# A change to a kernel

A Trainium2 kernel in Tile. Each change is traced through the code before it is run; then its result is given, and at the end why.

## The inputs

From the reference program:

~~~python
D_MODEL = 2048
BATCH = 1
SEQ = 128
DEPTH = 1
DEC_BATCH = 1
DEC_SEQ = 512
PAST_LEN = 128
GRID_W = 64
D_MIX = D_MODEL
D_A = D_MIX // 2
HEAD_A = 64
N_HEADS_A = D_A // HEAD_A
D_B = D_MIX - D_A
N_GROUPS_B = 8
HEAD_B = D_B // N_GROUPS_B
CHUNK = 128
DECAY_LORA = 64
A_LORA = 64
GATE_LORA = 160
C_SHIFT = 3 * D_A + DECAY_LORA + A_LORA + GATE_LORA
P_IN = C_SHIFT + 2 * D_B
D_FF = -(-8 * D_MODEL // (3 * 256)) * 256
RMS_EPS = 1e-6
GN_EPS = HEAD_A * 1e-5
LN_EPS = 1e-5
F32 = jnp.float32
kernel_name = 'hymba_rwkv7_gmlp_flow_step'
_drawn_inputs = setup_inputs
def setup_inputs(seed: int = 0) -> dict:
    key = jax.random.key(seed)
    ks = jax.random.split(key, 32)
    nrm = lambda k, shape, s: jax.random.normal(k, shape, F32) * s
    L = DEPTH
    return {
        'x_prompt': nrm(ks[0], (BATCH, SEQ, D_MODEL), 1.0),
        'x_sample': nrm(ks[1], (DEC_BATCH, DEC_SEQ, D_MODEL), 1.0),
        'state_rwkv': nrm(ks[2], (DEC_BATCH, DEPTH, 2, N_HEADS_A, HEAD_A, HEAD_A), 1.0),
        'c': nrm(ks[3], (DEC_BATCH, D_MODEL), 1.0),
        'c_ctx': nrm(ks[4], (D_MODEL,), 1.0),
        'w_mod': nrm(ks[5], (L, D_MODEL, 6 * D_MODEL), 0.5 * D_MODEL ** -0.5),
        'b_mod': nrm(ks[6], (L, 6 * D_MODEL), 0.02),
        'norm1_g': 1.0 + nrm(ks[7], (L, D_MODEL), 0.05),
        'w_in': nrm(ks[8], (L, D_MODEL, P_IN), D_MODEL ** -0.5),
        'mu_shift': jax.random.uniform(ks[9], (L, 4, C_SHIFT), F32, 0.0, 0.5),
        'w0': jax.random.uniform(ks[10], (L, 2, D_A), F32, -4.0, 1.0),
        'w2': nrm(ks[11], (L, 2, DECAY_LORA, D_A), 0.5 * DECAY_LORA ** -0.5),
        'a0': nrm(ks[12], (L, 2, D_A), 0.5),
        'a2': nrm(ks[13], (L, 2, A_LORA, D_A), 0.5 * A_LORA ** -0.5),
        'g2': nrm(ks[14], (L, GATE_LORA, D_A), GATE_LORA ** -0.5),
        'k_k': 0.85 + nrm(ks[15], (L, D_A), 0.05),
        'k_a': 1.0 + nrm(ks[16], (L, D_A), 0.05),
        'r_k': nrm(ks[17], (L, N_HEADS_A, HEAD_A), 0.1),
        'gn_w': 1.0 + nrm(ks[18], (L, N_HEADS_A, HEAD_A), 0.05),
        'gn_b': nrm(ks[19], (L, N_HEADS_A, HEAD_A), 0.02),
        'gmlp_ln_g': 1.0 + nrm(ks[20], (L, N_GROUPS_B, HEAD_B), 0.05),
        'gmlp_ln_b': nrm(ks[21], (L, N_GROUPS_B, HEAD_B), 0.02),
        'w_spatial': nrm(ks[22], (L, N_GROUPS_B, CHUNK, CHUNK), CHUNK ** -0.5),
        'b_spatial': 1.0 + nrm(ks[23], (L, N_GROUPS_B, CHUNK), 0.05),
        'w_out': nrm(ks[24], (L, D_MIX, D_MODEL), D_MIX ** -0.5),
        'norm2_g': 1.0 + nrm(ks[25], (L, D_MODEL), 0.05),
        'w_ffn_gate': nrm(ks[26], (L, D_MODEL, D_FF), D_MODEL ** -0.5),
        'w_ffn_up': nrm(ks[27], (L, D_MODEL, D_FF), D_MODEL ** -0.5),
        'w_ffn_down': nrm(ks[28], (L, D_FF, D_MODEL), D_FF ** -0.5),
        'final_norm_g': 1.0 + nrm(ks[29], (D_MODEL,), 0.05),
    }
def setup_inputs(seed=0):
    import zlib
    import numpy as np
    out = dict(_drawn_inputs(seed))
    spreads = {}
    factors = {'gn_w': 7.082,
     'gn_b': 21.765,
     'gmlp_ln_g': 7.976,
     'gmlp_ln_b': 31.368,
     'b_spatial': 7.773,
     'norm2_g': 4.023}
    for name, (base, spread) in spreads.items():
        noise = np.random.default_rng([zlib.crc32(name.encode()), seed]).standard_normal(out[name].shape)
        drawn = base * np.exp(spread * noise) if base else spread * noise
        out[name] = __import__('jax').numpy.asarray(drawn.astype(out[name].dtype))
    for name, factor in factors.items():
        out[name] = (out[name] * factor).astype(out[name].dtype)
    return out
~~~

## The kernel

This version passes the check below. Parts that the changes do not touch are left out, as marked.

~~~python
import itertools
import math
from contextlib import ExitStack
import concourse.bass as bass
import concourse.tile as tile
from concourse import mybir
from concourse.masks import make_identity
from concourse._compat import with_exitstack
F32 = mybir.dt.float32
F32R = mybir.dt.float32r
BF16 = mybir.dt.bfloat16
AF = mybir.ActivationFunctionType
# ... lines 13 to 16 left out
P = 128
D = 2048
KB = D // P
T = 640
NT = T // P
HALF = T // 2
# ... lines 23 to 31 left out
DFF = 5632
NFF = DFF // P
# ... lines 34 to 78 left out
F_R, F_G, F_X, F_Z, F_T, REC = 0, 128, 256, 384, 512, 576
# ... lines 80 to 118 left out
    def __init__(self, pool, bufs=1):
        self.pool, self.bufs, self.past = pool, bufs, {}
    def tile(self, shape, dtype, name, tag=None, bufs=None):
        kw = dict(tag=tag) if tag else {}
        t = self.pool.tile(shape, dtype, name=name, **kw, **({"bufs": bufs} if bufs else {}))
        old = self.past.setdefault(tag or name, [])
        old.append(t.tensor.name)
        if len(old) > (bufs or self.bufs):
            PRED[t.tensor.name] = old[-1 - (bufs or self.bufs)]
        return t
# ... lines 129 to 137 left out
        self.pool, self.tag, self.bufs, self.live = pool, tag, bufs, []
# ... lines 139 to 142 left out
    def tile(self, shape, dtype, name):
        assert self.free()
        t = self.pool.tile(shape, dtype, tag=self.tag, name=name, bufs=self.bufs)
        self.live.append([t, False])
        return t
# ... lines 148 to 161 left out
    def tile(self, shape, dtype, name):
        tag = self.idle.pop(0)
        t = self.pool.tile(shape, dtype, tag=tag, name=name)
        self.busy[id(t)] = tag, t
        return t
# ... lines 167 to 172 left out
        self.rest, self.of = rest, {tag: pool for pool, tags in homes for tag in tags.split()}
    def tile(self, shape, dtype, name, tag=None, **kw):
        t = dict(tag=tag) if tag else {}
        return self.of.get(tag or name, self.rest).tile(shape, dtype, name=name, **t, **kw)
# ... lines 177 to 270 left out
def flow_step(ctx: ExitStack, tc, x_prompt, x_sample, state_rwkv, c, c_ctx, w_mod, b_mod,
# ... lines 272 to 285 left out
    dp = ctx.enter_context(tc.tile_pool(name="dram", bufs=1, space=DRAM))
# ... lines 287 to 318 left out
    d_op = dp.tile([NFF // 2, 7, P, HALF], F32, name="d_op")
    d_os = dp.tile([NFF // 2, 3, P, 2, HALF], F32, name="d_os")
# ... lines 321 to 351 left out
    def chain(made):
        for a, b in zip(made, made[1:]):
            tc.add_manual_dep(b.ins, a.ins.name, mybir.DependencyInfo(
                mybir.DependencyClass.NoSync, mybir.DependencyReason.DATA), reason="chain")
# ... lines 356 to 367 left out
    with ExitStack() as ph:
# ... lines 369 to 474 left out
        def products(kbs):
            n, first, last = len(kbs), kbs[0] == 0, kbs[-1] == KB - 1
            for b, col in enumerate(FIRST):
# ... lines 478 to 482 left out
                for hf in range(2):
                    dst = early[b][:, HALF * hf:HALF * hf + HALF]
                    if b in KEEP:
                        if first:
                            kept[b, hf] = pe.tile([P, HALF], F32, tag="kept", name="kept", bufs=4)
                        win(kept[b, hf], kbs, hi, lo, hf, first, last)
                        if last:
                            S.copy(dst, kept[b, hf])
                    else:
                        ps = pe.tile([P, HALF], F32, tag="big", name="big", bufs=2)
                        win(ps, kbs, hi, lo, hf, True, True)
                        if first:
                            S.copy(dst, ps)
                        else:
                            V.tensor_add(dst, ps, dst)
# ... lines 498 to 506 left out
        mods = lambda kbs: itertools.chain(modulation(1, kbs), modulation(0, kbs))
# ... lines 508 to 519 left out
        for before, kbs in zip(SEGS, SEGS[1:]):
# ... lines 521 to 553 left out
    for (dst, a, n) in ((slice(0, 24), C_MU, 24), (slice(24, 26), C_MU2, 2), (slice(26, 27), C_MU3, 1)):
        V.tensor_add(c0c[:, dst], prm[:, a:a + n], prm[:, a + n:a + 2 * n])
        V.tensor_add(c0l[:, dst], prm[:, a + 2 * n:a + 3 * n], prm[:, a + 3 * n:a + 4 * n])
# ... lines 557 to 609 left out
    def shifted(dst, pr, b, n=P):
        dst, pr = dst[:n, :], pr[:n, :]
        for (lo, hi, v) in SEG:
            yield oS.activation(dst[:, lo:hi], pr[:, lo:hi], AF.Copy, scale=(c0c if v else c0l)[:n, b:b + 1])
        def add(o, i, m):
            return oV.scalar_tensor_tensor(out=o, in0=i, scalar=mucol(m, b)[:n, :], in1=o, op0=ALU.mult, op1=ALU.add)
        d3, q3 = v3(dst), v3(pr)
        yield add(d3[:, :, 1:CH], q3[:, :, 0:CH - 1], 0)
        yield add(d3[:, :, 0:CH - 1], q3[:, :, 1:CH], 1)
        yield add(dst[:, 576:577], pr[:, 575:576], 0)
        yield add(dst[:, 575:576], pr[:, 576:577], 1)
        yield add(dst[:, CH:LAT], pr[:, 0:LAT - CH], 2)
        yield add(dst[:, 0:LAT - CH], pr[:, CH:LAT], 3)
# ... lines 623 to 645 left out
    def turned(src, dst, name):
        for (t0, t1) in ((0, 4), (4, 5)):
            yield slots.free
            ps = slots.tile([P, 4, P], F32, name)
            yield [oT.transpose(ps[:, t - t0, :], src[:, t * P:(t + 1) * P], ident) for t in range(t0, t1)]
            yield oS.copy(dst[:, t0:t1, :], ps[:, 0:t1 - t0, :])
# ... lines 652 to 670 left out
    def take_k(pr, p, read):
# ... lines 672 to 678 left out
        sq = bk.tile([P, T], F32, tag="t1", name="sqk", bufs=2)
# ... lines 680 to 687 left out
        rb = bp.tile([P, NT, 2, CH], F32, tag="t2", name="rb", bufs=1)
# ... lines 689 to 698 left out
        for d in range(2):
            rev = (lambda ap: ap[:, :, ::-1]) if d else (lambda ap: ap)
            last = 0 if d else CH - 1
            sg = bk.tile([P, T], F32, tag="t1", name="sg", bufs=2)
            tha = bp.tile([P, T], F32, tag="t3", name="tha", bufs=1)
            for hf in range(2):
                s = slice(HALF * hf, HALF * hf + HALF)
                for h, dst in enumerate((sg, tha)):
# ... lines 707 to 711 left out
                    yield oS.activation(dst[:, s], ps, AF.Tanh, scale=0.5, bias=w0h[:, c:c + 1])
# ... lines 713 to 715 left out
            L = bp.tile([P, T], F32, tag="t2", name="L", bufs=1)
# ... lines 717 to 720 left out
            gam = bk.tile([P, T], F32, tag="t1", name="gam", bufs=2)
# ... lines 722 to 735 left out
            f = fs if d == 0 else bk.tile([P, T], F32, tag="t1", name="f", bufs=2)
# ... lines 737 to 801 left out
    def turned_x(p, d, X):
        for (c0, c1) in ((0, 4), (4, 8), (8, NCH)):
# ... lines 804 to 810 left out
            dst = d_S[p, :, d, c0:c1, F_X:F_X + P]
            yield oQ.dma_start(dst[:, :, 0:CH], XT[:, 0:c1 - c0, 0:CH])
            for h in range(2):
                yield oQ.dma_start(dst[hsl(h), :, CH:P], XT[osl(h), 0:c1 - c0, CH:P])
# ... lines 815 to 877 left out
    def take_gu(uu, g, read):
# ... lines 879 to 883 left out
        for (t0, t1) in ((0, 4), (4, 5)):
            yield slots.free
            ps = slots.tile([P, 4, P], F32, "psp")
            yield [oT.matmul(ps[:, t - t0, :], vt[:, t, :], wspT, start=True, stop=True) for t in range(t0, t1)]
            yield oV.tensor_tensor(out=sp[:, t0:t1, :], in0=ps[:, 0:t1 - t0, :],
                                  in1=bsp.unsqueeze(1).to_broadcast([P, t1 - t0, P]), op=ALU.add)
# ... lines 890 to 1031 left out
    parts, praw, ended = {}, [], {}
# ... lines 1033 to 1049 left out
    def parted():
        for n in range(N0, len(pieces)):
# ... lines 1052 to 1060 left out
            parts[n] = hi, lo
    def wides():
        for n in range(N0, len(pieces)):
            b, q = pieces[n]
            yield lambda: n in parts
            hi, lo = parts.pop(n)
# ... lines 1067 to 1097 left out
    big, slots = Ring(Kept(pb), "big", 3), Slots(Kept(pk), "g", 4)
    with tc.manual_schedule(engines={getattr(mybir.EngineType, e) for e in ("PE", "DVE", "Activation", "Pool", "SP")}):
# ... lines 1100 to 1102 left out
        plan.add(parted(), lambda: 1 if len(parts) < 1 else 6)
# ... lines 1104 to 1123 left out
    xau, xal = (xax.enter_context(tc.tile_pool(name=n, bufs=1, side="right")) for n in ("xau", "xal"))
    class xap:
        @staticmethod
        def tile(shape, dtype, tag, name):
            pool = xau if tag in UPPER else xal
            return pool.tile(shape, dtype, tag=tag, name=name)
    UPPER = [f"x1_{m}" for m in range(6)] + ["rs2"]
    x1T = [xap.tile([P, T], F32, tag=f"x1_{m}", name="x1T") for m in reversed(range(KB))][::-1]
    rsp = xap
# ... lines 1133 to 1164 left out
    def add_out(m, halves, hf=None):
        for (lo, hi, v) in ((0, HALF, 0), (HALF, LAT, 0), (LAT, T, 1)):
            if hf is not None and lo // HALF != hf:
                continue
            dst = x1T[m][:, lo:hi]
            o = HALF * (lo // HALF)
            V.scalar_tensor_tensor(out=dst, in0=halves[lo // HALF][:, lo - o:hi - o], scalar=modc[2][:, m, v:v + 1],
                                   in1=dst, op0=ALU.mult, op1=ALU.add)
    with ExitStack() as ph:
# ... lines 1174 to 1178 left out
        py = ph.enter_context(tc.tile_pool(name="py", bufs=1, space=PSUM))
# ... lines 1180 to 1326 left out
        def finish(p):
# ... lines 1328 to 1377 left out
            for (a, b) in hv:
# ... lines 1379 to 1382 left out
                        TE.matmul(ps[hsl(h), cc - a, :], u.Y[hsl(h), 1, cc, :], I2[hsl(h), :], start=True, stop=True)
                dst = v3(bv)[:, a:b, :]
                V.scalar_tensor_tensor(out=dst, in0=ps, scalar=prm[:, C_GW + p:C_GW + p + 1],
                                       in1=dst, op0=ALU.mult, op1=ALU.add)
            for hf in range(2):
                yield
                s = slice(HALF * hf, HALF * hf + HALF)
                ps = po.tile([P, HALF], F32, tag="g", name="pG2")
                four = ((g2h[:, 0, :], gh), (g2h[:, 0, :], gl), (g2l, gh), (g2h[:, 1, :], gq))
                for i, (l, r) in enumerate(four):
                    TE.matmul(ps, l, r[:, s], start=i == 0, stop=i == 3)
                V.scalar_tensor_tensor(out=bv[:, s], in0=bv[:, s], scalar=gb2[:, p:p + 1],
                                       in1=ps, op0=ALU.add, op1=ALU.mult)
            nc.sync.dma_start(d_o[p], bv)
            dump(f"o{p}", bv)
        def wout_b():
            for q in range(2):
                for kb in range(8 + 4 * q, 12 + 4 * q):
                    o_load(kb)
                    yield 0.1
                for m in range(KB):
                    if q == 0:
                        xc = x1T[m].rearrange("p (t n) -> p t n", n=P)
                        for t0, src in ((0, x_sample[0]), (4, x_prompt[0])):
                            n = src.shape[0] // P
                            load = nc.sync.dma_start(xc[:, t0:t0 + n, :],
                                                     src[:, m * P:(m + 1) * P].rearrange("(q t) c -> t q c", t=P))
                            behind(load, done_m[m - 3, 0] if m >= 4 else ended[len(pieces) - 4 + m].made)
                    for n, c in enumerate(wout(m, q)):
                        if q == 0 and n in (2, 6):
                            t0, t1 = ((0, 4), (4, 5))[n // 4]
                            ps = po.tile([P, 4, P], F32, tag="g", name="pxT")
                            for t in range(t0, t1):
                                TE.transpose(ps[:, t - t0, :], xc[:, t, :], ident)
                            S.copy(xc[:, t0:t1, :], ps[:, 0:t1 - t0, :])
                            yield 0.4
                        yield c
        load_s0(0)
        load_s0(1)
        for _ in range(4):
            load_next()
        m3 = Mixer()
        m3.add(wout_b(), 0.8 + 16 * 7.2)
        m3.run(4.0 + 8.0)
        for _ in range(NREC - 4):
            load_next()
        act, ends, nxt, gate = [], [], 0, gates()
        hops = OFF * (NPAIR - 1) + 26
        for hop in range(hops):
            for x in list(ends):
                if next(x[1], 0) == 0:
                    ends.remove(x)
            if hop >= 10:
                next(gate, None)
            if hop == OFF * nxt and nxt < NPAIR:
                act.append((nxt, recur(nxt)))
                nxt += 1
            for p, gen in sorted(act, key=lambda x: 2 - (hop - OFF * x[0]) % 3):
                if next(gen, None) is None:
                    act.remove((p, gen))
                    ends.append((p, finish(p)))
            m3.run(m3.left / (hops - hop - WTAIL))
        assert not act
        for kb in range(ends[0][0]):
            o_load(kb)
        while ends:
            for x in list(ends):
                if next(x[1], 0) == 0:
                    ends.remove(x)
                    o_load(x[0])
            m3.run(1.2)
        m3.drain()
    cbx.close()
    xcx, xdx, gux = ExitStack(), ExitStack(), ExitStack()
    dh = ctx.enter_context(tc.tile_pool(name="dh", bufs=1))
    gu = gux.enter_context(tc.tile_pool(name="gu", bufs=2))
    xdp = xdx.enter_context(tc.tile_pool(name="xdp", bufs=1))
    X = {}
    t1, t2 = slice(0, HALF), slice(HALF, T)
    PORD = (1, 2, 3, 7, 5, 6, 4)
# ... lines 1463 to 1469 stand in the diff
            x = xap.tile([P, 2, HALF], F32R, tag=SPARE[3 * (m - 4) + (3, 7, 6).index(i)], name="xo")
        else:
            k = m if i in (3, 6, 7) else j
            x = xpool(i, k).tile([P, 2, HALF], F32R, tag=f"xo{i}_{k}", name="xo")
        S.copy(x[:, 0, :], src)
        V.tensor_sub(x[:, 1, :], src, x[:, 0, :].bitcast(F32))
        X[i, j] = x
    rs = rsp.tile([P, T], F32, tag="rs2", name="rs2")
    def first_half(j):
        for kb in (j, j + 8):
            x = x1T[kb]
            G.tensor_tensor(out=x[:, t1], in0=x[:, t1], in1=rs[:, t1], op=ALU.mult)
            V.tensor_scalar(x[:, t1], x[:, t1], modc[4][:, kb, 0:1], modc[3][:, kb, 0:1], op0=ALU.mult, op1=ALU.add)
# ... lines 1483 to 1489 stand in the diff
            for w, k0 in ((w_ffn_gate, 0), (w_ffn_gate, 8), (w_ffn_up, 0), (w_ffn_up, 8)):
                pool, bufs = (gus[0], RAWB) if gus else (st, 3)
                raw = pool.tile([P, 4, P], F32, tag="raw", name="raw", bufs=bufs)
                f, r0 = ORDER[n], (k0 + 4 * q) * P
                nc.sync.dma_start(raw, w[0, r0:r0 + 512, f * P:f * P + P].rearrange("(k p) n -> p k n", p=P))
                PW.append(raw)
                yield
    first = load_plain()
    turn4 = itertools.cycle(range(4))
    def parts(raw, nk=4):
        pool, kw = (gus[-1], dict(bufs=1)) if gus and next(turn4) == 3 else (st, {})
        hi = pool.tile([P, 4, P], F32R, tag="hi", name="hi", **kw)
        lo = pool.tile([P, 4, P], F32R, tag="lo", name="lo", **kw)
        S.copy(hi[:, 0:nk], raw[:, 0:nk])
        V.tensor_sub(lo[:, 0:nk], raw[:, 0:nk], hi[:, 0:nk].bitcast(F32))
        return hi, lo
    with ExitStack() as ph:
        np_ = ph.enter_context(tc.tile_pool(name="np", bufs=2))
        pss = ph.enter_context(tc.tile_pool(name="pss", bufs=1, space=PSUM))
        pb2 = ph.enter_context(tc.tile_pool(name="pb2", bufs=2, space=PSUM))
        ones = np_.tile([P, P], F32, name="ones", bufs=1)
        V.memset(ones, 1.0)
        V.tensor_scalar_add(modc[4], modc[4], 1.0)
        V.tensor_tensor(out=modc[4], in0=modc[4],
                        in1=prm[:, C_N2:C_N2 + KB].unsqueeze(2).to_broadcast([P, KB, 2]), op=ALU.mult)
        ss = [pss.tile([P, HALF], F32, name=f"ss{hf}") for hf in range(2)]
        sqs = []
        def stats():
            hf, m, sq = sqs.pop(0)
            TE.matmul(ss[hf], ones, sq, start=(m == 0), stop=(m == KB - 1))
            if m == KB - 1:
                s = slice(HALF * hf, HALF * hf + HALF)
                V.tensor_scalar(rs[:, s], ss[hf], 1.0 / D, RMS_EPS, op0=ALU.mult, op1=ALU.add)
                S.activation(rs[:, s], rs[:, s], AF.Sqrt)
                V.reciprocal(rs[:, s], rs[:, s])
        def fetched_w():
            for n in range(4 * KB):
                raw = st.tile([P, 4, P], F32, tag="raw", name="raw", bufs=3)
                m, q = divmod(n % (2 * KB), 2)
                nc.sync.dma_start(raw, w_out[0, 4 * q * P:(4 * q + 4) * P, m * P:(m + 1) * P].rearrange("(k p) n -> p k n", p=P))
                pool, kw = (np_, dict(bufs=1)) if n % 4 == 3 else (st, {})
                hi = pool.tile([P, 4, P], F32R, tag="hi", name="hi", **kw)
                lo = pool.tile([P, 4, P], F32R, tag="lo", name="lo", **kw)
                S.copy(hi, raw)
                V.tensor_sub(lo, raw, hi.bitcast(F32))
                yield hi, lo
        pieces_w = fetched_w()
        soon = [next(pieces_w) for _ in range(2)]
        for hf in range(2):
            s = slice(HALF * hf, HALF * hf + HALF)
            for m in range(KB):
                pool = pbig if m % 2 == 0 else pb2
                ps = pool.tile([P, HALF], F32, tag="big", name="big")
                for q in range(2):
                    hi, lo = soon.pop(0)
                    soon.extend(itertools.islice(pieces_w, 1))
                    for k in range(4):
                        kb = 4 * q + k
                        TE.matmul(ps, hi[:, k, :], o_hi[kb][:, s], start=(kb == 0), stop=False)
                        TE.matmul(ps, hi[:, k, :], o_lo[kb][:, s], start=False, stop=False)
                        TE.matmul(ps, lo[:, k, :], o_hi[kb][:, s], start=False, stop=(kb == 7))
                if hf and m == KB - 1:
                    for _ in range(3):
                        next(first)
                if len(sqs) > hf:
                    stats()
                add_out(m, [ps, ps], hf)
                nc.sync.dma_start(d_x1[m][:, s], x1T[m][:, s])
                sq = np_.tile([P, HALF], F32, tag="sq2", name="sq2", bufs=3)
                S.activation(sq, x1T[m][:, s], AF.Square)
                sqs.append((hf, m, sq))
                if hf and m % 2:
                    first_half(m // 2)
        for _ in range(2):
            READY.append(parts(PW.pop(0)))
        while sqs:
            stats()
    obx.close()
    xcp = xcx.enter_context(tc.tile_pool(name="xcp", bufs=1, side="right"))
    def second_half(j):
        for kb, i in ((j, 5), (j + 8, 4)):
            x = x1T[kb]
            V.tensor_tensor(out=x[:, t2], in0=x[:, t2], in1=rs[:, t2], op=ALU.mult)
            for (lo, hi, v) in ((HALF, LAT, 0), (LAT, T, 1)):
                S.activation(x[:, lo:hi], x[:, lo:hi], AF.Identity, scale=modc[4][:, kb, v:v + 1],
                             bias=modc[3][:, kb, v:v + 1])
            operand(i, j, x[:, t2])
    def sums(j):
        a11, a21, a12, a22 = x1T[j][:, t1], x1T[j][:, t2], x1T[j + 8][:, t1], x1T[j + 8][:, t2]
        s3 = gu.tile([P, HALF], F32, tag="s3", name="s3")
        V.tensor_sub(s3, a11, a21)
        operand(7, j, s3)
        V.tensor_add(a21, a21, a22)
        V.tensor_sub(a11, a21, a11)
        operand(6, j, a11)
        V.tensor_sub(a12, a12, a11)
        operand(3, j, a12)
    pP = ctx.enter_context(tc.tile_pool(name="pP", bufs=8, space=PSUM))
    hooks, lag = [], [LAG]
    def tick():
        while len(hooks) > lag[0]:
            hooks.pop(0)()
    def combined(out, a, b, nk=4):
        for o, p, q in zip(out, a, b):
            G.tensor_tensor(out=o[:, 0:nk], in0=p[:, 0:nk], in1=q[:, 0:nk], op=ALU.subtract)
    CP, DONE = {}, {}
    def plain(e):
        n, q, hs = PLAIN[e]
        for u in range(2):
            for b in range(2):
                hi, lo = READY.pop(0)
                next(loads, None)
# ... lines 1602 to 1608 stand in the diff
                    ps, i = CP[n, u, h], ((1, 2), (5, 4))[h][b]
                    for k in range(4):
                        xk = X[i, 4 * q + k]
                        m = DONE.get((n, u, h), 0)
                        DONE[n, u, h] = m + 3
                        TE.matmul(ps, hi[:, k, :], xk[:, 0, :], start=m == 0, stop=False)
                        TE.matmul(ps, hi[:, k, :], xk[:, 1, :], start=False, stop=False)
# ... lines 1616 to 1627 stand in the diff
        for j in range(4, 8):
            second_half(j)
        plain(2)
        plain(3)
        for j in range(4):
            second_half(j)
        for j in JORD[:2]:
            sums(j)
        for n in range(2):
            plain_out(n, 0)
        plain(4)
        plain(5)
        for j in JORD[2:4]:
            sums(j)
        plain(6)
        for j in JORD[4:]:
# ... lines 1644 to 1652 stand in the diff
    def seven(b11, b12, b21, b22, x, hook, nk=4, bank=fresh, last=True, then=()):
        def combine(out, a, b):
            combined(out, a, b, nk)
        t3 = [st.tile([P, 4, P], F32, tag="raw", name="t3", bufs=3) for _ in b11]
        combine(t3, b22, b12)
        combine(b12, b12, b11)
        src = {1: b11, 2: b21, 3: b22, 7: t3, 5: b12, 6: b22, 4: b21}
        order = [raw for i in PORD for raw in src[i]]
        order, ready = order[len(ahead):], ahead[:]
        ahead.clear()
        while len(ready) < 2:
            ready.append(parts(order.pop(0), nk))
        then = list(then)
        for o, i in enumerate(PORD):
            ps, filled = bank(i)
            nq = len(b11)
            for q in range(nq):
                hi, lo = ready.pop(0)
                if order:
                    ready.append(parts(order.pop(0), nk))
                elif then:
                    step = then.pop(0)
                    ahead.append(parts(WD[step], CHK[steps[step[0]][0]]))
                for k in range(nk):
                    xk = x(i, 4 * q + k)
                    f, l = q == 0 and k == 0 and not filled, q == nq - 1 and k == nk - 1 and last
                    TE.matmul(ps, hi[:, k, :], xk[:, 0, :], start=f, stop=False)
                    TE.matmul(ps, hi[:, k, :], xk[:, 1, :], start=False, stop=False)
                    TE.matmul(ps, lo[:, k, :], xk[:, 0, :], start=False, stop=l)
            if i == 3:
                combine(b22, b22, b12)
                combine(b21, b21, b22)
            if last:
                hooks.append(lambda o=o, ps=ps: hook(o, ps))
            tick()
            yield o
    tags = lambda *js: itertools.cycle([f"x1_{j}" for j in js])
    wtags, stags, ctags = tags(13, 2, 11, 10, 4, 3, 12, 5, 14, 15), tags(8, 1, 0, 9), tags(6, 7, 0, 8)
    starts = [sum(CHK[:c]) for c in range(len(CHK))]
    steps = [(c, n) for c in range(len(CHK)) for n in (range(8) if c % 2 == 0 else range(7, -1, -1))]
    WD, XD = {}, {}
    def load_down(s):
        if s < len(steps):
            c, n = steps[s]
            for b, r, m in (("11", 0, 0), ("21", 1, 0), ("22", 1, 1), ("12", 0, 1)):
                raw = xap.tile([P, 4, P], F32, tag=next(wtags), name="rawd")
                r0 = (starts[c] + r * NFF // 2) * P
                nc.sync.dma_start(raw[:, 0:CHK[c], :], w_ffn_down[
                    0, r0:r0 + CHK[c] * P, (2 * n + m) * P:(2 * n + m + 1) * P].rearrange("(k p) n -> p k n", p=P))
                WD[s, b] = raw
                yield
    SPLIT = (3, 5, 4)
    def load_ops(c):
        got = {}
        new = lambda i, k: xpool(i, k).tile([P, 2, HALF], F32R, tag=f"xo{i}_{k}", name="xd")
        def direct(i):
            for k in range(CHK[c]):
                XD[i, k] = x = new(i, k)
                nc.sync.dma_start(x.bitcast(F32), d_os[starts[c] + k, SPLIT.index(i)])
        def load(i):
            for k in range(0, CHK[c], 2):
                n = min(2, CHK[c] - k)
                t = xap.tile([P, 2, HALF], F32, tag=next(stags), name="opd")
                nc.sync.dma_start(t[:, 0:n, :], d_op[starts[c] + k:starts[c] + k + n, i - 1].rearrange("k p t -> p k t"))
                got.setdefault(i, []).append((k, n, t))
        def part(i):
            for k, n, t in got[i]:
                for q in range(n):
                    XD[i, k + q] = x = new(i, k + q)
                    S.copy(x[:, 0, :], t[:, q, :])
                    (G if (k + q) in POOLK else V).tensor_tensor(out=x[:, 1, :], in0=t[:, q, :],
                                                               in1=x[:, 0, :].bitcast(F32), op=ALU.subtract)
        load(1)
        load(2)
        yield
        part(1)
        load(7)
        yield
        part(2)
        direct(3)
        load(6)
        yield
        part(7)
        yield
        direct(5)
        part(6)
        yield
        direct(4)
        yield
    ops = iter(())
    AT, BT = (2, 4, 6), (0, 1)
    WB = {}
    def load_w(n):
        if n < NFF:
            f = ORDER[n]
            for b, w, k0 in (("11", w_ffn_gate, 0), ("21", w_ffn_gate, 8), ("22", w_ffn_up, 8), ("12", w_ffn_up, 0)):
                for q in range(2):
                    raw = gu.tile([P, 4, P], F32, tag="raw", name="raw", bufs=RAWB)
                    r0 = (k0 + 4 * q) * P
# ... lines 1752 to 1758 stand in the diff
    def stores(p):
        a, b = acts
        a11, a21, a12, a22 = a[:, t1], a[:, t2], b[:, t1], b[:, t2]
        s3 = gu.tile([P, HALF], F32, tag="s3", name="s3", bufs=2)
        put = lambda i, src: nc.sync.dma_start(d_op[p, i - 1], src)
        G.tensor_tensor(out=s3, in0=a11, in1=a21, op=ALU.subtract)
        put(7, s3)
        G.tensor_tensor(out=a21, in0=a21, in1=a22, op=ALU.add)
        whole.append((p, 4, a22))
        G.tensor_tensor(out=a11, in0=a21, in1=a11, op=ALU.subtract)
        put(6, a11)
        whole.append((p, 5, a21))
        G.tensor_tensor(out=a12, in0=a12, in1=a11, op=ALU.subtract)
        whole.append((p, 3, a12))
        acts.clear()
    whole = []
    def part(n=1):
        while whole and n:
            n -= 1
            p, i, src = whole.pop(0)
            hi = gu.tile([P, HALF], F32R, tag="sp", name="sp", bufs=3)
            lo = src.bitcast(F32R)
            tc.keep_in_program_order(S.copy(hi, src))
            V.tensor_sub(lo, src, hi.bitcast(F32))
            for k, x in enumerate((hi, lo)):
                nc.sync.dma_start(d_os[p, SPLIT.index(i), :, k], x.bitcast(F32))
    tmp = lambda tag: gu.tile([P, HALF], F32, tag=tag, name=tag, bufs=1)
    class Gate:
        def __init__(self, f):
            self.f, self.ps = f, {}
        def __call__(self, o, p):
            f, ps = self.f, self.ps
            ps[PORD[o]] = p
            if o < 3:
                part()
            if o == 1:
                self.c = xap.tile([P, 2, HALF], F32, tag=f"x1_{(14, 5)[f % 2]}", name="c")
                self.pa = tmp("pa")
                S.copy(self.pa, ps[1])
                V.tensor_add(self.c[:, 0, :], ps[2], self.pa)
            elif o == 4:
                self.act = act = (gu.tile([P, T], F32, tag="act3", name="act", bufs=1) if f % 3 == 2 else
                                  xap.tile([P, T], F32, tag=f"x1_{6 + f % 3}", name="act"))
                S.copy(act[:, t2], ps[5])
                V.tensor_add(act[:, t1], ps[3], act[:, t2])
            elif o == 5:
                act = self.act
                self.pq = pq = tmp("pq")
                V.tensor_add(pq, ps[6], self.pa)
                V.tensor_add(act[:, t1], act[:, t1], pq)
                V.tensor_add(pq, ps[7], pq)
                V.tensor_add(act[:, t2], act[:, t2], pq)
            elif o == 6:
                c, act = self.c, self.act
                V.tensor_add(c[:, 1, :], ps[4], self.pq)
                S.activation(c, c, AF.Silu)
                V.tensor_mul(act, act, c.rearrange("p h t -> p (h t)"))
                acts.append(act)
                for i, h in (((1, t1),), ((2, t1),))[f % 2]:
                    nc.sync.dma_start(d_op[f // 2, i - 1], act[:, h])
                if f % 2:
# ... lines 1820 to 1826 stand in the diff
            if o == 2:
                loads = itertools.chain(loads, load_w(f + 2))
            if o > 2:
                next(loads, None)
                next(loads, None)
            if f == NFF - 1:
                if o == 1:
                    ops = load_ops(0)
                    next(ops)
                if o in AT:
                    next(ops)
                if o > 3:
                    next(dloads)
    for _ in range(2):
        next(dloads)
    while hooks:
        hooks.pop(0)()
    part(3)
    xdx.close()
    gux.close()
    dn = ctx.enter_context(tc.tile_pool(name="dn", bufs=1))
    acc = dn.tile([P, 8, 7 * HALF], F32, name="acc")
    sse = dn.tile([P, NT, 8], F32, name="sse")
    slot = lambda n, i: acc[:, n, (i - 1) * HALF:i * HALF]
    def seg(h):
        return ((0, HALF, 0),) if h == 0 else ((0, LAT - HALF, 0), (LAT - HALF, HALF, 1))
    class Sum:
        begun = set()
        def __init__(self, n):
            self.n, self.first = n, n not in Sum.begun
            Sum.begun.add(n)
        def __call__(self, o, p):
            dst = slot(self.n, PORD[o])
            if self.first and o % 2:
                S.copy(dst, p)
            elif self.first:
                V.tensor_copy(dst, p)
            else:
                V.tensor_add(dst, dst, p)
    xqs = {}
    def load_x1(n):
        if n >= 0:
            xqs[n] = [xap.tile([P, T], F32, tag=f"x1_{(1, 9)[m]}", name="x1d") for m in range(2)]
            for m in range(2):
                nc.sync.dma_start(xqs[n][m], d_x1[2 * n + m])
    class Last:
        def __init__(self, n):
            self.n, self.ps = n, {}
        def out(self, m, h):
            for (lo, hi, v) in seg(h):
                s = slice(h * HALF + lo, h * HALF + hi)
                V.scalar_tensor_tensor(out=self.cs[m][:, s], in0=self.cs[m][:, s], scalar=modc[5][:, 2 * self.n + m, v:v + 1],
                                       in1=self.xs[m][:, s], op0=ALU.mult, op1=ALU.add)
        def __call__(self, o, p):
            n, ps = self.n, self.ps
            ps[PORD[o]] = p
            if o == 1:
                self.xs = xqs.pop(n)
                self.cs = [xap.tile([P, T], F32, tag=next(ctags), name="cd") for _ in range(2)]
                self.tp = tp = xap.tile([P, 2, HALF], F32, tag="rs2", name="tp")
                S.copy(tp[:, 0], ps[1])
                V.tensor_add(self.cs[0][:, t1], ps[2], tp[:, 0])
                self.out(0, 0)
            elif o == 4:
                act = self.cs[1]
                S.copy(act[:, t2], ps[5])
                V.tensor_add(act[:, t1], ps[3], act[:, t2])
            elif o == 5:
                act, pa, pq = self.cs[1], self.tp[:, 0], self.tp[:, 1]
                V.tensor_add(pq, ps[6], pa)
                V.tensor_add(act[:, t1], act[:, t1], pq)
                V.tensor_add(pq, ps[7], pq)
                V.tensor_add(act[:, t2], act[:, t2], pq)
                self.out(1, 0)
            elif o == 6:
                nc.sync.dma_start(acc[:, n, 5 * HALF:5 * HALF + 256],
                                  final_norm_g[n * 256:(n + 1) * 256].partition_broadcast(P))
                V.tensor_add(self.cs[0][:, t2], ps[4], self.tp[:, 1])
                later.append((2, lambda: (self.out(1, 1), self.out(0, 1))))
                later.append((ROWO, self.rows))
# ... lines 1907 to 1911 left out
                pr = pP.tile([P, 2, 256], F32, tag="P", name="prd")
# ... lines 1913 to 1932 left out
    held = {}
    for s, (c, n) in enumerate(steps):
        b11, b21, b22, b12 = ([WD.pop((s, b))] for b in ("11", "21", "22", "12"))
        dloads = itertools.chain(dloads, load_down(s + 2))
        final, turn, after = c == NC - 1, s % 8 == 7 and c < NC - 1, s % 8 == 0 and c > 0
# ... lines 1938 to 2016 left out
~~~

## The check

Each version is built for the chip and then run in the instruction-level simulator with its race detector on. The run must end, and the outputs must be finite and agree with the reference within bounds. A version can fail by a data race, a semaphore race, a deadlock, NaN or inf, wrong values, a read of memory that it has not written, or a refusal by the build. The simulator fills memory that was never written with NaN and refuses most reads of bytes that still belong to an earlier tile. Tile gives a tile its slot at its first write; tiles of one tag take their slots in the order in which the code first writes them, while other ready work may be reordered; a deadlock over slots is found when the kernel is built. The race detector takes semaphore waits and drains, with what follows from them, as order. Queue order serves between TensorE's matmuls and transposes, except in the row-tile case below; on another engine it does not order a compute instruction's write after an earlier compute instruction's read, whatever the distance. It also counts as data races, when nothing orders them, two engines on one PSUM bank and 32-partition quadrant, reads included; two matmuls from different row tiles of one tiling mode into one bank and quadrant; and two Pool instructions in which different Q7 cores both read or both write the same 16 partitions, the cores being counted from each operand's start partition. A wait on an engine's compute instruction covers its earlier compute instructions. Most reads of SBUF or PSUM bytes last written under another tensor's name are refused, padding included.

## Change 1, to the kernel above

~~~diff
--- before.py
+++ after.py
@@ -1463,7 +1463,7 @@
     def xpool(i, j):
         return xep if i < 3 and j < 4 else xcp if j < 4 else xdp
     JORD = (6, 7, 0, 1, 2, 3, 4, 5)
-    SPARE = ["rs2"] + [f"x1_{m}" for m in (15, 0, 8, 1, 9, 2, 10, 3, 11, 4, 12)]
+    SPARE = ["rs2"] + [f"x1_{m}" for m in (15, 0, 8, 9, 1, 10, 11, 2, 12, 4, 3)]
     def operand(i, j, src):
         m = JORD.index(j)
         if i in (3, 6, 7) and m >= 4:
@@ -1483,7 +1483,9 @@
         operand(1, j, x1T[j][:, t1])
         operand(2, j, x1T[j + 8][:, t1])
     ORDER = tuple(f for p in range(NFF // 2) for f in (p, p + NFF // 2))
-    PLAIN = ((0, 0, (0,)), (1, 0, (0,)), (0, 1, (0,)), (1, 1, (0, 1)), (0, 1, (1,)), (0, 0, (1,)), (1, 0, (1,)))
+    PLAIN = ((0, 0, (0,)), (1, 0, (0,)), (0, 1, (0,)), (1, 1, (0, 1)), (0, 1, (1,)), (0, 0, (1,)), (1, 0, (1,)),
+             (2, 0, (0, 1)), (2, 1, (0, 1)))
+    NPL = 3
     PW, READY, gus = [], [], [gu, dh]
     def load_plain():
         for n, q, _ in PLAIN:
@@ -1602,7 +1604,7 @@
                 if PW:
                     READY.append(parts(PW.pop(0)))
                 elif len(ahead) < 2:
-                    ahead.append(parts(WB[2, "11", len(ahead)]))
+                    ahead.append(parts(WB[NPL, "11", len(ahead)]))
                 for h in hs:
                     if (n, u, h) not in CP:
                         CP[n, u, h] = pP.tile([P, 512], F32, tag="P", name="C")[:, 0:HALF]
@@ -1616,12 +1618,14 @@
                         TE.matmul(ps, lo[:, k, :], xk[:, 0, :], start=False, stop=m == 45)
     def plain_out(n, h):
         if h == 0:
-            acts.append(xap.tile([P, T], F32, tag=f"x1_{6 + n}", name="act"))
-        pa, dst = tmp("pa"), acts[n][:, (t1, t2)[h]]
+            plains[n] = (xap.tile([P, T], F32, tag="x1_14", name="act") if n == 1 else
+                         gu.tile([P, T], F32, tag="act3", name="act", bufs=1))
+            acts.append(plains[n])
+        pa, dst = tmp("pa"), plains[n][:, (t1, t2)[h]]
         S.activation(pa, CP[n, 0, h], AF.Silu)
         V.tensor_mul(dst, pa, CP[n, 1, h])
         if h == 0:
-            nc.sync.dma_start(d_op[0, n], dst)
+            nc.sync.dma_start(d_op[n // 2, n % 2], dst)
     def first_blocks():
         plain(0)
         plain(1)
@@ -1644,9 +1648,16 @@
             sums(j)
         for n in range(2):
             plain_out(n, 1)
-        for j in JORD:
+        stores(0)
+        part(3)
+        plain(7)
+        for j in range(4):
             operand(5, j, x1T[j][:, t2])
-        stores(0)
+        plain(8)
+        for j in range(4, 8):
+            operand(5, j, x1T[j][:, t2])
+        for h in range(2):
+            plain_out(2, h)
     def fresh(i):
         return pP.tile([P, 512], F32, tag="P", name=f"P{i}")[:, 0:HALF], False
     ahead = []
@@ -1752,7 +1763,8 @@
                     nc.sync.dma_start(raw, w[0, r0:r0 + 512, f * P:f * P + P].rearrange("(k p) n -> p k n", p=P))
                     WB[n, b, q] = raw
                     yield
-    loads = itertools.chain(first, load_w(2), load_w(3))
+    loads = itertools.chain(first, load_w(NPL), load_w(NPL + 1))
+    plains = {}
     for _ in range(9):
         next(loads)
     acts = []
@@ -1820,7 +1832,7 @@
                     stores(f // 2)
     dloads = itertools.chain(load_down(0), load_down(1))
     first_blocks()
-    for f in range(2, NFF):
+    for f in range(NPL, NFF):
         b = {n: [WB.pop((f, n, q)) for q in range(2)] for n in ("11", "12", "21", "22")}
         bs = b["11"], b["12"], b["21"], b["22"]
         for o in seven(*bs, lambda i, k: X[i, k], Gate(f)):
~~~

### Trace

1. The diff, in order.
 - `SPARE`: reorders the x1 tags that hold operands 3, 7, 6 of the last four `j` of `JORD`.
 - `PLAIN`: adds `(2, 0, (0, 1))` and `(2, 1, (0, 1))`; `NPL = 3`.
 - `plain`: the `ahead` weights come from `WB[NPL, "11", ...]`.
 - `plain_out`: acts move from x1_6 and x1_7 to `act3` in `gu` (n = 0, 2) and x1_14 (n = 1); a dict `plains`; DMA to `d_op[n // 2, n % 2]`.
 - `first_blocks`: `stores(0)`, `part(3)`, `plain(7)`, operand 5 for j 0..3, `plain(8)`, operand 5 for j 4..7, `plain_out(2, h)`.
 - `loads` and the main loop start at `NPL`.

2. Weight count. `load_plain` yields 9*4 = 36 raws. Three are taken earlier and nine by `for _ in range(9)`. The 36 trips of `plain` then call `next(loads, None)` once each. The total is 48: 36 from `first`, 8 from `load_w(3)`, 4 from `load_w(4)`. Before it was 3+9+28 = 40 = 28+12, so the same 12 run ahead. `PW` is popped 2+34 = 36 times, so trips 34 and 35 take `WB[3, "11", 0]` and `WB[3, "11", 1]`, loaded first in `load_w(3)`. The main loop at f = 3 then chains `load_w(5)`. The counts agree.

3. Accumulation groups. Each `CP[2, u, h]` receives 2(b)*4(k)*3 = 24 matmuls per call, 48 in two. `start=m == 0` falls on the first and `stop=m == 45` on the last matmul of the last triple. The Trainium skill's PSUM page has the first matmul clear the bits of its whole bank and quadrants. Each `CP` tile is its own [P, 512] F32 bank, so no other group is cleared.

4. PSUM slots. `pP` has 8. Blocks 0 and 1 fill all eight (2*2*2). `plain(7)` asks for four more. The first four ever written are (0,0,0), (0,1,0), (1,0,0), (1,1,0), released by `plain_out(0, 0)` and `plain_out(1, 0)`. Do those releases depend on `plain(7)`? Their multiply writes `act3` and x1_14. x1T[14] is last used in `sums(6)`, which precedes and whose operands have m = 0, hence ordinary pools. `act3` is unused before. No dependence back.

5. Operand 5 contents. `second_half` makes X[5, j] from x1T[j][:, t2], the unsummed a21; `sums` later adds a22 into that x1T half. `plain(7)` needs the unsummed value for k 0..3 and takes the `X` entries before `operand(5, j, ...)` replaces them; `plain(8)` does the same for 4..7. X[4], X[1], X[2] are not replaced. The new tile of tag xo5_j waits for the old one's readers, the matmuls. The seven-product loop at f = 3 sees the summed version. Values agree.

6. Tags under the new `SPARE`, index 3*(m-4)+(0 for 3, 1 for 7, 2 for 6).
 - j=2: 3 in rs2, 7 in x1_15, 6 in x1_0.
 - j=3: 3 in x1_8, 7 in x1_9, 6 in x1_1.
 - j=4: 3 in x1_10, 7 in x1_11, 6 in x1_2.
 - j=5: 3 in x1_12, 7 in x1_4, 6 in x1_3.

 Twelve distinct tags, none being x1_14 or x1_6. All are [P, 640] fp32 in size.

7. Could these slots form a cycle? X[7,3] needs x1T[9], done after `sums(1)`. X[3,3] needs x1T[8], done after `sums(0)`. X[7,4] needs x1T[11], done after `sums(3)`, whose X[3,3] is free to run. X[6,2] needs x1T[0], which needs `operand(5, 0)`, which needs `plain(7)`. X[6,4] needs x1T[2], hence X[6,2] and `operand(5, 2)`. X[7,5] needs x1T[4], hence X[6,4] and `operand(5, 4)`, after `plain(8)`. `plain(7)` and `plain(8)` read only operands 1, 2, 4, 5. The graph is acyclic.

8. The `s3` ring, two slots. The s3 of `sums(5)` is held until X[7,5] is written, after `plain(8)`. The s3 of `stores(0)` takes the slot of `sums(4)`, released by X[7,4] in x1_11, independent of operand 5. So `stores(0)` completes before `plain(7)` is required to.

9. `part(3)` holds `tc.keep_in_program_order(S.copy(hi, src))`, now traced after the copy of X[6,2], which waits on x1_0, and before the copy of X[5,0], which frees x1_0. Does this close a loop on ScalarE? If the call only keeps later copies from overtaking it, or orders marked instructions among themselves, the copy needs only `stores(0)`, which step 8 shows is free. If it also had to follow every earlier ScalarE instruction, the order would be X[6,2], part, X[5,0], and a deadlock. The printed lines do not define the call, so no fault can be established from them. The new `SPARE` order, which frees `stores(0)` from operand 5, fits the first reading.

10. Reuse of `act3`. `plain_out(2, 0)` writes it after plains[0] is released. Its readers are the `d_op` DMAs, the `stores(0)` subtractions and addition, and the entry `(0, 5, a21)`. `part(3)` drains all three entries of `whole` beforehand, so no reader is traced after the new tile. Bytes are written by the multiply in t1 and t2 before any read.

11. Bookkeeping. `stores(0)` clears `acts`; `plain_out(2, 0)` appends plains[2]; f = 3 appends its own and calls `stores(1)`. `d_op[1, 0]` for n = 2 matches the gate's i = 1 for even f, and n = 1 goes to `d_op[0, 1]`. `plains` is bound before `first_blocks()`. f = 3 uses x1_6 for act, free after `operand(5, 6)`, and x1_5 for `c`, free after `operand(5, 5)` and the sums of j = 5. f = 5 uses `act3` after `stores(1)` and its parts.

12. Last block. `load_ops(0)` writes x1_8, x1_1, x1_0, x1_9, now holding X[3,3], X[6,3], X[6,2], X[7,3]. Their last readers are the f = 43 matmuls, which do not need the loaded data. `load_down` starts with x1_13, x1_2, x1_11, x1_10, x1_4; x1_2 waits for product 6, also independent.

13. Legality. The new ScalarE and VectorE operations of `plain_out(2, h)` read PSUM and write SBUF, with one PSUM input each. Pool touches only SBUF in `stores`. No new SBUF tag is added.

14. Weighing. Counts, values, banks and slots close. The riskiest new placement is `part(3)` ahead of the operand-5 copies; step 8 frees what it waits for, and only a strict two-sided meaning of its ordering call would deadlock. The forecast is a pass.

Verdict before the run: it passes the check (chance of passing: 70 in 100).

### Result

The version passed the check. It also gave the right result on a Trainium2 chip.

## Why change 1 passed

A near version deadlocked:

~~~text
DeadlockException: Deadlock detected!
Tile rawd_33226 (needed by I-33227, InstDMACopy from kernel.py::1710) is waiting for a slot of tag 'x1_4' of pool 'xau' (bufs=1); all of that tag's slots are held by x1T_13924.
Tile pa_20970 (needed by I-20971, InstActivation from kernel.py::1625) is waiting for a slot of tag 'pa' (without tag= or offset=, a tile's tag is its name) of pool 'gu' (bufs=1); all of that tag's slots are held by pa_20965.
Tile act_20964 (needed by I-20967, InstTensorTensor from kernel.py::1626) is waiting for a slot of tag 'x1_6' of pool 'xal' (bufs=1); all of that tag's slots are held by x1T_13922.
[cut]
~~~

From that version to this one:

~~~diff
--- before.py
+++ after.py
@@ -1464,5 +1464,5 @@
         return xep if i < 3 and j < 4 else xcp if j < 4 else xdp
     JORD = (6, 7, 0, 1, 2, 3, 4, 5)
-    SPARE = ["rs2"] + [f"x1_{m}" for m in (15, 0, 8, 9, 1, 10, 11, 2, 12, 14, 3)]
+    SPARE = ["rs2"] + [f"x1_{m}" for m in (15, 0, 8, 9, 1, 10, 11, 2, 12, 4, 3)]
     def operand(i, j, src):
         m = JORD.index(j)
@@ -1619,5 +1619,5 @@
     def plain_out(n, h):
         if h == 0:
-            plains[n] = (xap.tile([P, T], F32, tag=f"x1_{6 + n}", name="act") if n < 2 else
+            plains[n] = (xap.tile([P, T], F32, tag="x1_14", name="act") if n == 1 else
                          gu.tile([P, T], F32, tag="act3", name="act", bufs=1))
             acts.append(plains[n])
@@ -1650,4 +1650,5 @@
             plain_out(n, 1)
         stores(0)
+        part(3)
         plain(7)
         for j in range(4):
@@ -1804,5 +1805,5 @@
                 part()
             if o == 1:
-                self.c = xap.tile([P, 2, HALF], F32, tag=f"x1_{(13, 5)[f % 2]}", name="c")
+                self.c = xap.tile([P, 2, HALF], F32, tag=f"x1_{(14, 5)[f % 2]}", name="c")
                 self.pa = tmp("pa")
                 S.copy(self.pa, ps[1])
~~~

The easiest place to break was the home of the first act tile. `plain(7)` asks for four PSUM tiles when blocks 0 and 1 hold all eight. The four oldest are freed by `plain_out(0, 0)` and `plain_out(1, 0)`, so their output must not wait for anything behind `plain(7)`.

The near version put that output in `f"x1_{6 + n}"`. The message shows it: `act_20964` waits for x1_6, held by `x1T_13922`, and `pa_20970` waits behind `pa_20965`, which the same stuck multiply should read. By the code, the last reader of x1T[6] is `operand(5, 6)`, after `plain(8)`. It needs the slot of the old X[5, 6], which `plain(8)` still reads. `plain(8)` accumulates into the tiles `plain(7)` opens, and those wait for `plain_out`. The loop closes. The message names the waits, not every link; the x1_4 wait is likely a consequence.

The passing version uses `act3` for n = 0 and `x1_14` for n = 1. x1T[14] ends with `sums(6)`, earlier, and `SPARE` does not contain x1_14. Since n = 2 takes `act3` again, `part(3)` after `stores(0)` traces the last reads of the first act beforehand. The deciding rule, that a tile waits until its tag's slot is released, is shown by the message; the check adds that a tile gets its slot at its first write.

The trace in hindsight. The forecast was right. Step 4 decided it: it asked whether the releases of the four oldest PSUM tiles depend on `plain(7)`, and closed that by the homes `act3` and x1_14. Steps 7 and 10 closed the spare slots and the reuse of `act3`. Step 9 rested on a guess about `tc.keep_in_program_order`, whose definition is not printed. The build found no deadlock, so a strict meaning that closes a loop here is ruled out; its exact meaning stays open. Step 14 called `part(3)` the riskiest placement, while the near version's message points to the act tile's slot, which step 4 had closed.

To carry over. When extra work that needs PSUM slots is placed before the last reads of old SBUF tiles, check that the instructions freeing those PSUM slots do not write into a tag released only by those later reads.
